# A change to a kernel

A Trainium2 kernel in raw Bass. Each change is traced through the code before it is run; then its result is given, and at the end why.

## The inputs

From the reference program:

~~~python
D_MODEL = 2048
BATCH = 1
SEQ = 256
DEPTH = 1
BRANCH_WIDTH = 1024
N_BRANCH = 3
GLA_HEADS = 4
GLA_DK = 128
GLA_DV = 256
GLA_RANK = 16
GLA_TAU = 16.0
GLA_CHUNK = 64
SWA_Q_HEADS = 16
SWA_KV_HEADS = 2
SWA_HEAD_DIM = 64
SWA_WINDOW = 128
MOBA_HEADS = 8
MOBA_HEAD_DIM = 128
MOBA_BLOCK = 256
MOBA_TOPK = 3
MOBA_Q_CHUNK = 16
DEEPNORM_ALPHA = (2 * DEPTH) ** 0.25
DEEPNORM_BETA = (8 * DEPTH) ** -0.25
LN_EPS = 1e-5
RMS_EPS = 1e-6
IN_SPLITS = (
    GLA_HEADS * GLA_DK, GLA_HEADS * GLA_DK, GLA_HEADS * GLA_DV, GLA_RANK, BRANCH_WIDTH,
    SWA_Q_HEADS * SWA_HEAD_DIM, SWA_KV_HEADS * SWA_HEAD_DIM, SWA_KV_HEADS * SWA_HEAD_DIM, BRANCH_WIDTH,
    MOBA_HEADS * MOBA_HEAD_DIM, MOBA_HEADS * MOBA_HEAD_DIM, MOBA_HEADS * MOBA_HEAD_DIM, BRANCH_WIDTH,
    N_BRANCH * D_MODEL,
)
VALUE_SEGMENTS = (2, 7, 11)
D_IN = sum(IN_SPLITS)
_first_inputs = first_inputs
_narrow_inputs = first_inputs
MIX_WIDTH = D_MODEL
CONV_CH = MIX_WIDTH // 2
CONV_GROUPS = 8
CHUNK = 64
def setup_inputs(seed=0):
    out = dict(first_inputs(seed))
    for name, value in second_inputs(seed + 1).items():
        if name != "x":
            out[name + "_2"] = value
    for name, value in third_inputs(seed + 2).items():
        if name != "x":
            out[name + "_3"] = value
    return out
def setup_inputs(seed=0):
    import zlib
    import numpy as np
    out = dict(_drawn_inputs(seed))
    spreads = {}
    factors = {'swa_sinks': 3.647, 'b_i_3': 6.288}
    for name, (base, spread) in spreads.items():
        noise = np.random.default_rng([zlib.crc32(name.encode()), seed]).standard_normal(out[name].shape)
        drawn = base * np.exp(spread * noise) if base else spread * noise
        out[name] = __import__('jax').numpy.asarray(drawn.astype(out[name].dtype))
    for name, factor in factors.items():
        out[name] = (out[name] * factor).astype(out[name].dtype)
    return out
~~~

## The kernel

This version passes the check below. Parts that the changes do not touch are left out, as marked.

~~~python
import math
from contextlib import ExitStack, contextmanager
import concourse.bass as bass
from concourse import mybir
import numpy as np
F32 = mybir.dt.float32
F32R = mybir.dt.float32r
I32 = mybir.dt.int32
ALU = mybir.AluOpType
ACT = mybir.ActivationFunctionType
AX = mybir.AxisListType.X
ds = bass.ds
P = 128
S = 256
D = 2048
KT = D // P
CH = 2
TW = 512
RING = 4
AHEAD = RING - 1
# ... lines 21 to 62 left out
MERGE = KT // CH + BW // P // CH
# ... lines 64 to 69 left out
    def now(self, sem, k=0):
# ... lines 71 to 73 left out
    def next(self, sem, k=1):
# ... lines 75 to 86 left out
class Section:
    def __init__(self, n, chunks, first, tiles, u0):
        self.n, self.chunks, self.first, self.tiles, self.u0 = n, chunks, first, tuple(tiles), u0
    def more(self, it):
        return it * (2 * self.chunks // RING)
    def chunk(self, u, c):
        return self.first + (u ^ self.u0) * self.chunks + c
    def taken(self, t):
        u = (t + self.u0) % 2
        return u, self.tiles[u] + t // 2 + 1
def plan_weights():
    first = [("aqk", 2), ("av", 2), ("bq", 2), ("bkv", 1), ("cqk", 4), ("cv", 2), ("ag", 2), ("bg", 2),
             ("cg", 2), ("merge", 12), ("wo", 4)]
    second = [("cval", 2), ("cgate", 2), ("qkv", 6), ("z", 2), ("ba", 1), ("wout2", 4),
              ("gu", 2 * D_FF2 // TW), ("down2", 4)]
    third = [("qkm", 3), ("qi", 1), ("vm", 2), ("qkc", 2), ("vc", 1), ("qka", 3), ("va", 2), ("om", 2),
             ("wout3", 4), ("up3", D_FF3 // TW), ("down3", 4)]
    order = first + second + third
    tiles, plan, widths, landed, u0 = [0, 0], {}, [], [], 0
    for name, n in order:
        chunks = {"down2": D_FF2 // P // CH, "down3": D_FF3 // P // CH}.get(name, KT // CH)
        plan[name] = Section(n, chunks, len(widths), tiles, u0)
        total = n * (chunks + BW // P // CH) if name == "merge" else n * chunks
        for c in range(total):
            widths.append(WIDTHS.get(name, TW))
            before = landed[-RING] if len(landed) >= RING else 0
            landed.append(before + 16)
        if name == "merge":
            tiles = [t + n for t in tiles]
        else:
            tiles[u0] += (n + 1) // 2
            tiles[1 - u0] += n // 2
            u0 = (u0 + n) % 2
    return plan, widths, landed
def tiles_of(eng, sec, unroll=False, opens=False):
# ... lines 122 to 135 left out
def build(nc, I, out):
    plan, widths, landed = plan_weights()
    ctx = ExitStack()
    with ctx:
        free = [-(-nc.sbuf_base // 32) * 32]
        def sb(name, shape, dt=F32, at=None):
            if at is None:
                at = free[0]
                free[0] += -(-4 * int(np.prod(shape[1:])) // 32) * 32
            return nc.alloc_sbuf_tensor_at(name, shape, dt, offset=at)
        def sem(name):
            return ctx.enter_context(nc.semaphore(name))
        ring = sb("ring", [P, RING, CH, TW])
# ... lines 149 to 156 stand in the diff
        xtok_r = sb("xtok_r", [P, 2, D], F32R, xtok_at)
        ln_at = free[0]
        ln_gb = sb("ln_gb", [P, 2, D])
        ln_r = sb("ln_r", [P, 2 * D], F32R, ln_at)
        ARENA = 20480
        arena_at = free[0]
        arena = sb("arena", [P, ARENA])
        arena_r = sb("arena_r", [P, ARENA], F32R, arena_at)
        def rounded(name, at, *shape):
            return sb(name, [P, *shape], F32R, arena_at + 4 * at)
        y1_hi, y1_lo = rounded("y1_hi", 10240, 24, S), rounded("y1_lo", 0, 24, S)
        m_hi, m_lo = rounded("m_hi", 16384, KT, S), rounded("m_lo", 6144, KT, S)
        y_hi, y_lo = rounded("y_hi", 4096, KT, S), rounded("y_lo", 0, KT, S)
        h_hi, h_lo = rounded("h_hi", 16384, RING, CH, S), rounded("h_lo", 18432, RING, CH, S)
        ident_r = sb("ident_r", [P, P], F32R)
        ident = ident_r[:].bitcast(F32)
        ones = sb("ones", [P, P])
        upper = sb("upper", [P, S])
        causal = sb("causal", [P, 384])
        band = sb("band", [P, 384])
        causalT = sb("causalT", [P, 384])
        ndist = sb("ndist", [P, 384])
        levels = sb("levels", [P, 7, P])
        colp = sb("colp", [P, 8, R_ALL])
        bmc = sb("bmc", [P, 3, KT])
        small = sb("small", [P, 512])
        alrT = arena[0:G_RANK, 19456:19456 + S]
        gwu = arena[0:G_RANK, 19712:19712 + 512]
        alr_w = arena[:, 4096:4096 + KT * G_RANK].rearrange("p (k c) -> p k c", c=G_RANK)
        alr_hi, alr_lo = rounded("alr_hi", 4352, KT, G_RANK), rounded("alr_lo", 4608, KT, G_RANK)
        ps = ctx.enter_context(nc.psum_tensor("ps", [P, 8, 512], F32))
# ... lines 188 to 208 left out
        w_landed = [sem(f"w_landed{s}") for s in range(RING)]
        hi_ready = [sem(f"hi_ready{s}") for s in range(RING)]
        lo_ready = [sem(f"lo_ready{s}") for s in range(RING)]
        w_used = [sem(f"w_used{s}") for s in range(RING)]
# ... lines 213 to 215 left out
        tile_done = [sem(f"tile_done{u}") for u in range(2)]
        tile_free = [sem(f"tile_free{u}") for u in range(2)]
# ... lines 218 to 221 left out
        dve_order, act_order, pool_order = sem("dve_order"), sem("act_order"), sem("pool_order")
# ... lines 223 to 242 left out
        silu_ready, y_gated, m_split = sem("silu_ready"), sem("y_gated"), sem("m_split")
        logits_ready, logits_used = sem("logits_ready"), sem("logits_used")
        max_ready, exp_done, probs_ready = sem("max_ready"), sem("exp_done"), sem("probs_ready")
        probsT_ready, probsT_out, o_ready, o_used = sem("probsT_ready"), sem("probsT_out"), sem("o_ready"), sem("o_used")
        sq_ready, ss_ready, root_ready = sem("sq_ready"), sem("ss_ready"), sem("root_ready")
# ... lines 248 to 253 stand in the diff
        y1 = area(0, 24, S)
        mergedT = area(6144, KT, S)
        sig = ln_gb[:, 0, 0:4 * S].rearrange("p (a s) -> p a s", a=4)
        mtmp = ln_gb[:, 0, 4 * S:8 * S].rearrange("p (a s) -> p a s", a=4)
        a_qk, a_v = area(6144, 8, S), area(8192, 2, BW)
# ... lines 259 to 268 left out
        y2 = area(0, KT, S)
# ... lines 270 to 277 left out
        l2_sq, l2_rn = xT[:, 0:KT, :], area(12288, 16, S)
# ... lines 279 to 288 left out
        hid = area(0, D_FF3 // P, S)
        f_sg = area(16384, 2, 4, S)
# ... lines 291 to 298 left out
        y3 = area(0, KT, S)
# ... lines 300 to 305 left out
        kif_w = area(11264, KT, W_KIF)
        kif_hi, kif_lo = rounded("kif_hi", 14976, KT, W_KIF), rounded("kif_lo", 18944, KT, W_KIF)
# ... lines 308 to 370 left out
        def _(sp):
# ... lines 372 to 374 left out
            def load(g, more, pieces):
                if g >= RING:
                    sp.wait_ge(lo_ready[g % RING], g // RING + more)
                at = 0
                for src in pieces:
                    sp.dma_start(ring[:, g % RING, :, at:at + src.shape[1]], src.rearrange(row, p=P))\
                      .then_inc(w_landed[g % RING], 16)
                    at += src.shape[1]
            def rows(c):
                return slice(c * CH * P, (c + 1) * CH * P)
            def tile_loads(name, w, col, width=TW, second=None, after=None, order=None):
                sec = plan[name]
                for t, u, it in tiles_of(sp, sec):
                    at = held(col + t * width if second is None else col + (u ^ sec.u0) * second + it * width)
                    for c in range(sec.chunks):
                        load(sec.chunk(u, c), sec.more(it), [w[rows(c if order is None else order[c]), ds(at, width)]])
                        if after is not None and t == 0:
                            after(c)
            def parameters(c):
                if c == RING:
                    sp.wait_ge(table_zeroed, 1)
                if c < RING:
                    return
                for dst, src in params[5 * (c - RING):5 * (c - RING) + 5]:
                    sp.dma_start(dst, src).then_inc(par_landed, 16)
            def piece_loads(name, w, pieces):
                sec = plan[name]
                for c in range(sec.chunks):
                    load(sec.first + c, 0, [w[rows(c), col:col + width] for col, width in pieces])
# ... lines 404 to 414 left out
            with sp.Fori(0, 4) as j:
                for b in range(3):
                    gate_at = held(C_MG + b * D + j * TW)
                    branch_at = held(j * TW)
                    for c in range(MERGE):
                        g, more = sec.first + b * MERGE + c, j * (3 * MERGE // RING)
                        if c < sec.chunks:
                            load(g, more, [w[rows(c), ds(gate_at, TW)]])
                        elif c > sec.chunks:
                            load(g, more, [I["w_branch"][rows(b * (BW // P // CH) + c - sec.chunks), ds(branch_at, TW)]])
# ... lines 425 to 432 left out
            tile_loads("gu", I["w_gate_up_2"], 0, second=D_FF2)
            tile_loads("down2", I["w_down_2"], 0)
            w = I["w_in_3"]
            for col, width, at in ((C_KI, 72, 0), (C_IF, 12, 72)):
                sp.dma_start(kif_w[:, :, at:at + width], w[:, col:col + width].rearrange("(k p) c -> p k c", p=P))\
# ... lines 438 to 447 left out
            tile_loads("up3", I["w_up_3"], 0)
            tile_loads("down3", I["w_down_3"], 0)
            for c in range(4):
                sp.wait_ge(x_cols, 4 * 4 + c + 1)
                sp.dma_start(out.rearrange("(t p) c -> p t c", p=P)[:, :, c * TW:(c + 1) * TW],
                             xtok[:, :, c * TW:(c + 1) * TW]).then_inc(out_written, 16)
# ... lines 454 to 467 left out
        def _(pe):
            n = Count()
            def products(out, left, right, start, stop):
                first = pe.matmul(out, left[0], right[0], start=start, stop=False)
                pe.matmul(out, left[0], right[1], start=False, stop=False)
                return first, pe.matmul(out, left[1], right[0], start=False, stop=stop)
            def chunk(g, more):
                pe.wait_ge(lo_ready[g % RING], g // RING + 1 + more)
            def tile(kind, u, g, more, chunks, src, width, opens=None, side=None):
                for c in range(chunks):
                    s = (g + c) % RING
                    if opens is not None:
                        normed, base = opens
                        if c in (2, 4):
                            transpose_x(range(c + 2, c + 4), normed)
# ... lines 483 to 488 stand in the diff
                            if kind == "F":
                                out, go = ps[:, 2 * u + e // 2, (e % 2) * S:(e % 2) * S + S], go and e % 2 == 0
                                end = end and (e % 2 == 1 or e == width // P - 1)
                                wv = [v[:, s, k, e * P:(e + 1) * P] for v in (w_hi, w_lo)]
                                first, last = products(out, wv, [v[:, k, :] for v in x], go, end)
                            else:
                                out = ps[:, 2 * u + e, 0:width]
                                wv = [v[:, s, k, 0:width] for v in (w_hi, w_lo)]
                                first, last = products(out, [v[:, k, e * P:(e + 1) * P] for v in x], wv, go, end)
                            if k == 0 and e == 0 and g + c > 0:
                                first.then_inc(w_used[(g + c - 1) % RING], 1)
                    if c == chunks - 1:
                        last.then_inc(tile_done[u], 1)
                    if side is not None:
                        next(side)
            def stationary(hi, lo, at=0):
                return lambda c, s: [v[:, at + c * CH:at + (c + 1) * CH, :] for v in (hi, lo)]
            def project(name, kind, src=stationary(x_hi, x_lo), width=TW, side=None):
                sec = plan[name]
# ... lines 508 to 520 stand in the diff
                def src(c, s):
                    pe.wait_ge(y_part, parts(c))
                    return stationary(y_hi, y_lo)(c, s)
                return src
            def project_pieces(name, ops, side=None):
                sec = plan[name]
# ... lines 527 to 529 left out
                pe.wait_ge(tile_free[u], sec.tiles[u])
                for c in range(sec.chunks):
                    g = sec.first + c
                    chunk(g, 0)
                    for k in range(CH):
                        x = [v[:, c * CH + k, :] for v in (x_hi, x_lo)]
                        banks = set()
                        for kind, col, m, bank, at in ops:
                            w = [v[:, g % RING, k, col:col + m] for v in (w_hi, w_lo)]
                            for e in range(1 if kind == "F" else 2):
                                go = c == 0 and k == 0 and bank not in banks
                                end = c == sec.chunks - 1 and k == CH - 1 and (kind, col, e) == closes[bank]
                                if kind == "F":
                                    first, last = products(ps[0:m, bank, at:at + S], w, x, go, end)
                                else:
                                    first, last = products(ps[:, bank, at + e * m:at + e * m + m],
                                                           [v[:, e * P:(e + 1) * P] for v in x], w, go, end)
                                if not banks and k == 0 and g > 0:
                                    first.then_inc(w_used[(g - 1) % RING], 1)
                                banks.add(bank)
                    if c == sec.chunks - 1:
                        last.then_inc(tile_done[u], 1)
# ... lines 552 to 559 left out
            def transpose_x(groups, normed):
                for g in groups:
                    if g % 2 == 0 and normed:
# ... lines 563 to 624 left out
            def inputs_of(A):
                if A.kind == "swa":
                    pe.wait_ge(root_ready, n.next(root_ready, 2))
                    pe.wait_ge(tile_free[plan["bkv"].u0], plan["bkv"].taken(0)[1])
# ... lines 629 to 642 left out
            def taken(name):
                for t in range(plan[name].n):
                    u, count = plan[name].taken(t)
                    pe.wait_ge(tile_free[u], count)
# ... lines 647 to 788 left out
            def square_sums(src, heads, tiles):
                pe.wait_ge(sq_ready, n.next(sq_ready))
                for g in range(heads // 2):
                    if g >= 4:
                        pe.wait_ge(root_ready, n.next(root_ready))
                    for e in range(tiles):
                        v = src[:, 2 * g * tiles:(2 * g + 2) * tiles, :].rearrange("p (h e) s -> p h e s", e=tiles)
                        last = pe.matmul(ps[:, 4 + g % 4, :].rearrange("p (h s) -> p h s", h=2), ones[:], v[:, :, e, :],
                                         start=(e == 0), stop=(e == tiles - 1))
# ... lines 798 to 801 left out
            project_opening("aqk", False)
# ... lines 803 to 809 left out
            for k in range(KT):
                for i, (w, x) in enumerate(((alr_hi, x_hi), (alr_hi, x_lo), (alr_lo, x_hi))):
                    last = pe.matmul(ps[0:G_RANK, 6, 0:S], w[:, k, :], x[:, k, :], start=(k == 0 and i == 0),
                                     stop=(k == KT - 1 and i == 2))
# ... lines 814 to 816 left out
            project("bq", "F", side=side)
            project_pieces("bkv", [("F", 0, P, 0, 0), ("F", P, P, 0, S)], side)
            project("cqk", "F", side=side)
            project("cv", "T", side=side)
            project("ag", "F", side=side)
            project("bg", "F", side=side)
            project("cg", "F", side=side)
            sec = plan["merge"]
            with pe.Fori(0, 4) as j:
                for b in range(3):
                    it, g, more = 3 * j + b, sec.first + b * MERGE, j * (3 * MERGE // RING)
                    gate, branch = sec.u0, 1 - sec.u0
                    pe.wait_ge(tile_free[gate], sec.tiles[gate] + it)
                    tile("F", gate, g, more, sec.chunks, stationary(x_hi, x_lo), TW)
                    pe.wait_ge(tile_free[branch], sec.tiles[branch] + it)
                    pe.wait_ge(y_split, 2 * b + 2)
                    tile("F", branch, g + sec.chunks, more, MERGE - sec.chunks, stationary(y1_hi, y1_lo, 8 * b), TW)
            def merged(c, s):
                pe.wait_ge(m_split, c // 2 + 1)
                return stationary(m_hi, m_lo)(c, s)
            project("wo", "T", merged)
            project_opening("cval")
            project("cgate", "F")
            project("qkv", "F")
            project("z", "F")
# ... lines 842 to 846 left out
            project_pieces("ba", [("F", 0, 16, 0, 0)])
# ... lines 848 to 907 left out
            by_head(0, lambda h: d_tt[:, 2 * h + 1], head(d_vb, 1))
            pe.wait_ge(fac_ready, n.next(fac_ready))
            for h in range(GD_H):
                o = ps[:, 4 + h // 2, (h % 2) * S:(h % 2 + 1) * S]
                pe.matmul(o, d_vn[:, 0, h * P:(h + 1) * P], d_at[:, h, 0:S], start=True, stop=False)
                last = pe.matmul(o[:, P:S], d_vn[:, 1, h * P:(h + 1) * P], d_at[:, h, S:384], start=False, stop=True)
# ... lines 914 to 920 stand in the diff
            project_opening("qkm", side=side)
            project("qi", "F", side=side)
            project("vm", "T", width=384, side=side)
            project("qkc", "F", side=side)
            project("vc", "T", side=side)
            project("qka", "F", side=side)
            project("va", "T", width=384, side=side)
            project("om", "F", width=384, side=side)
            def mixed(c, s):
                pe.wait_ge(y_part, n.now(y_part) + (2, 3, 5, 5, 5, 5, 6, 6)[c])
# ... lines 931 to 937 stand in the diff
        def _(act):
            n = Count()
            def link(ins):
                ins.then_inc(act_order, 1)
                act.wait_ge(act_order, n.next(act_order))
            for c in range(4):
                act.dma_start(xtok[:, :, c * TW:(c + 1) * TW], I["x"].rearrange("(t p) c -> p t c", p=P)[:, :, c * TW:(c + 1) * TW])\
                   .then_inc(x_landed[c], 16)
            def split(g, more=0, rows=None):
                s, width = g % RING, TW
                if isinstance(more, int):
                    g, more = g + more * RING, 0
                    if g >= len(widths):
                        return
                    width = widths[g]
                act.wait_ge(w_landed[s], landed[g] + more * 16)
                if g >= RING:
                    act.wait_ge(w_used[s], g // RING + more)
                last = act.activation(w_hi[:, s, :, 0:width], ring[:, s, :, 0:width], ACT.Copy)
                if rows is not None:
                    last = act.activation(h_hi[:, s], hid[:, rows:rows + CH, :], ACT.Copy)
                last.then_inc(hi_ready[s], 1)
            def splits(sec, u, it, hidden=False, before=None, side=None, every=1):
                for c in range(AHEAD, AHEAD + sec.chunks):
                    if before is not None:
                        before(c - AHEAD)
                    split(sec.chunk(u, c), sec.more(it), c % sec.chunks * CH if hidden else None)
# ... lines 965 to 979 left out
            def prime_hidden(name):
                for c in range(AHEAD):
                    s = (plan[name].first + c) % RING
                    act.activation(h_hi[:, s], hid[:, c * CH:(c + 1) * CH, :], ACT.Copy).then_inc(h_primed_hi, 1)
            def take_x(groups):
                for g in groups:
                    act.wait_ge(xTp_ready, n.next(xTp_ready))
                    act.activation(x_hi[:, 2 * g:2 * g + 2, :].rearrange("p a s -> p (a s)"), ps[:, 4 + g % 4, :], ACT.Copy)\
# ... lines 988 to 991 left out
            def gates(name, dst, func, width=TW):
                sec = plan[name]
                per = width // P
                for t, u, it in tiles_of(act, sec):
                    splits(sec, u, it)
                    act.wait_ge(tile_done[u], sec.tiles[u] + it + 1)
                    act.activation(dst[:, ds(t * per, per), :].rearrange("p a s -> p (a s)"),
                                   ps[:, 2 * u:2 * u + 2, :].rearrange("p a s -> p (a s)")[:, 0:per * S],
                                   func).then_inc(tile_free[u], 1)
            def exp_steps(seq):
# ... lines 1002 to 1006 left out
                for s in range(4 * len(seq) + (8 if late else 6)):
# ... lines 1008 to 1025 left out
                    if s % 4 == 0 and 0 <= g < len(seq):
# ... lines 1027 to 1029 left out
                        for u in range(A.outs):
                            act.wait_ge(probsT_ready, at[probsT_ready] + outs(g) + u + 1)
                            act.activation(A.pT[:, u], ps[:, 6 + u, 0:384], ACT.Copy).then_inc(probsT_out, 1)
# ... lines 1033 to 1083 left out
            def silu_conv(t):
                act.wait_ge(conv3_done, t + 1)
                v = m3_qk[:, 4 * t:4 * t + 4]
                act.activation(v, v, ACT.Silu).then_inc(silu3_done, 1)
# ... lines 1088 to 1091 left out
            def hi_part3(ready, a, b):
                if ready is not None:
                    act.wait_ge(y3_ready, ready)
                act.activation(y_hi[:, a:b], y3[:, a:b], ACT.Copy).then_inc(y3_hi, 1)
# ... lines 1096 to 1125 left out
            def hi_part(p):
# ... lines 1127 to 1129 left out
                act.activation(y1_hi[:, 4 * p:4 * p + 4, :], y1[:, 4 * p:4 * p + 4, :], ACT.Copy).then_inc(y_hi_ready, 1)
# ... lines 1131 to 1143 left out
            def at_start(t):
                taken = opening(None)
                def before(c):
                    if t == 0:
                        taken(c)
                    elif c == 6:
                        act.wait_ge(par_landed, 16 * len(params))
                        act.activation(alr_hi[:], alr_w, ACT.Copy).then_inc(alr_hi_ready, 1)
# ... lines 1152 to 1159 left out
            for name in ("ag", "bg", "cg"):
                for t, u, it in tiles_of(act, plan[name], True):
                    splits(plan[name], u, it, side=side)
                    act.wait_ge(tile_done[u], plan[name].taken(t)[1])
                    if q >= 2:
                        act.wait_ge(y_gated, q - 1)
                    act.activation(gated[:, q % 2].rearrange("p a s -> p (a s)"),
                                   ps[:, 2 * u:2 * u + 2, :].rearrange("p a s -> p (a s)"), ACT.Silu).then_inc(tile_free[u], 1)
# ... lines 1168 to 1171 left out
            with act.Fori(0, 4) as j:
                for b in range(3):
                    g, more = sec.first + b * MERGE + AHEAD, j * (3 * MERGE // RING)
                    for c in range(sec.chunks):
                        if c + AHEAD == sec.chunks - 1:
                            new = g - AHEAD + sec.chunks
                            act.wait_ge(lo_ready[new % RING], new // RING + more)
                            act.dma_start(ring[:, new % RING],
                                          I["w_branch"][b * BW:b * BW + CH * P, ds(j * TW, TW)].rearrange(row, p=P))\
                               .then_inc(w_landed[new % RING], 16)
                        split(g + c, more)
                    act.wait_ge(tile_done[gate], sec.tiles[gate] + 3 * j + b + 1)
                    act.wait_ge(tile_free[branch], sec.tiles[branch] + 3 * j + b)
                    for cb in range(4):
                        last = act.activation(sig[:, cb], ps[:, 2 * gate + cb // 2, (cb % 2) * S:(cb % 2 + 1) * S], ACT.Sigmoid,
                                              bias=bmc[:, b, ds(4 * j + cb, 1)])
                        if cb == 3:
                            last.then_inc(tile_free[gate], 1)
                    for c in range(sec.chunks, MERGE):
                        split(g + c, more)
            act.wait_ge(stage_over, 1)
            load_ln(I["ln_g"], I["ln_b"])
# ... lines 1194 to 1208 stand in the diff
            sec = plan["qkv"]
            before = n.next(vec_ready, 2)
            for t, u, it in tiles_of(act, sec):
                splits(sec, u, it)
                act.wait_ge(tile_done[u], sec.tiles[u] + it + 1)
                act.wait_ge(vec_ready, before - 1 + t)
                act.activation(c_raw[:, u, :, RP:RP + S], ps[:, 2 * u:2 * u + 2, :].rearrange("p a (c s) -> p (a c) s", c=2),
                               ACT.Copy).then_inc(tile_free[u], 1)
            sec = plan["z"]
            for t, u, it in tiles_of(act, sec):
# ... lines 1219 to 1221 left out
                act.activation(v, v, ACT.Silu).then_inc(silu_done, 1)
                act.wait_ge(tile_done[u], sec.tiles[u] + 1)
                act.activation(c_z[:, 4 * t:4 * t + 4, :].rearrange("p a s -> p (a s)"),
                               ps[:, 2 * u:2 * u + 2, :].rearrange("p a s -> p (a s)"), ACT.Silu).then_inc(tile_free[u], 1)
# ... lines 1226 to 1236 left out
            for t in range(8):
                last = act.activation(y2[:, t], c_acc[:, t], ACT.Silu, bias=colp[:, t, R_CLB:R_CLB + 1],
# ... lines 1239 to 1246 left out
            with n.loop(act, 7, {xp_ready: 4}):
                for g in range(4):
                    act.wait_ge(xp_ready, n.next(xp_ready))
                    act.activation(d_xs[:, 4 * g:4 * g + 4].rearrange("p a b -> p (a b)"), ps[:, g, :],
                                   ACT.Copy).then_inc(xs_ready, 1)
# ... lines 1252 to 1258 left out
            hidden_gate("gu", lambda: load_ln(I["ln2_g_2"], I["ln2_b_2"]))
            act.wait_ge(tile_free[1], plan["gu"].tiles[1] + plan["gu"].n // 2)
# ... lines 1261 to 1264 left out
            def third_rows():
# ... lines 1266 to 1268 left out
                act.activation(kif_hi[:], kif_w, ACT.Copy).then_inc(kif_hi_ready, 1)
# ... lines 1270 to 1274 left out
            for t, u, it in tiles_of(act, sec, True):
                splits(sec, u, it, side=side)
                act.wait_ge(tile_done[u], sec.taken(t)[1])
                act.activation(e_gate[:, 3 * t:3 * t + 3, :].rearrange("p a s -> p (a s)"),
                               ps[:, 2 * u:2 * u + 2, :].rearrange("p a s -> p (a s)")[:, 0:3 * S],
                               ACT.Sigmoid).then_inc(tile_free[u], 1)
            hi_part3(3, 9, 12)
            load_ln(I["ln1_g_3"], I["ln1_b_3"])
            root_table()
            pass_by("wout3", unroll=True)
            ln_roots()
            sec = plan["up3"]
# ... lines 1287 to 1296 stand in the diff
            prime_hidden("down3")
            root_table()
            pass_by("down3", hidden=True, unroll=True)
            ln_roots()
        @block.vector
        def _(dve):
            n = Count()
            def link(ins):
                ins.then_inc(dve_order, 1)
                dve.wait_ge(dve_order, n.next(dve_order))
            def tt(o, a, b, op):
                return dve.tensor_tensor(o, a, b, op)
# ... lines 1309 to 1315 left out
            def constants():
# ... lines 1317 to 1342 left out
                link(tsc(ndist[:, P:S], ndist[:, P:S], -float(P), ALU.add))
# ... lines 1344 to 1357 left out
            def split(g, more=0, rows=None):
                s, width = g % RING, TW
                if isinstance(more, int):
                    g, more = g + more * RING, 0
                    if g >= len(widths):
                        return
                    width = widths[g]
                dve.wait_ge(hi_ready[s], g // RING + 1 + more)
                last = tt(w_lo[:, s, :, 0:width], ring[:, s, :, 0:width], w_hi[:, s, :, 0:width].bitcast(F32), ALU.subtract)
                if rows is not None:
                    last = tt(h_lo[:, s], hid[:, rows:rows + CH, :], h_hi[:, s].bitcast(F32), ALU.subtract)
                last.then_inc(lo_ready[s], 1)
            def splits(sec, u, it, hidden=False, before=None, side=None, every=1):
                for c in range(AHEAD, AHEAD + sec.chunks):
                    if before is not None:
                        before(c - AHEAD)
                    split(sec.chunk(u, c), sec.more(it), c % sec.chunks * CH if hidden else None)
# ... lines 1375 to 1391 left out
            def prime_hidden(name, times):
                for c in range(AHEAD):
                    s = (plan[name].first + c) % RING
                    dve.wait_ge(h_primed_hi, AHEAD * times + c + 1)
                    tt(h_lo[:, s], hid[:, c * CH:(c + 1) * CH, :], h_hi[:, s].bitcast(F32), ALU.subtract)\
                        .then_inc(h_primed, 1)
            def take_x(groups):
                for g in groups:
                    dve.wait_ge(xh_ready, n.next(xh_ready))
                    lo, hi = (v[:, 2 * g:2 * g + 2, :].rearrange("p a s -> p (a s)") for v in (x_lo, x_hi))
# ... lines 1402 to 1406 left out
            def take(name, dst, kind, width=TW, before=None, side=None):
                sec = plan[name]
                for t, u, it in tiles_of(dve, sec, before is not None or side is not None):
                    splits(sec, u, it, before=before and before(t), side=side)
                    dve.wait_ge(tile_done[u], sec.tiles[u] + it + 1)
                    if kind == "F":
                        per = width // P
                        dve.tensor_copy(dst[:, ds(t * per, per), :].rearrange("p a s -> p (a s)"),
                                        ps[:, 2 * u:2 * u + 2, :].rearrange("p a s -> p (a s)")[:, 0:per * S])\
                           .then_inc(tile_free[u], 1)
                    else:
                        dve.tensor_copy(dst[:, :, ds(t * width, width)], ps[:, 2 * u:2 * u + 2, 0:width])\
                           .then_inc(tile_free[u], 1)
            def take_narrow(name, m, bank, nar, dst):
                u, count = plan[name].taken(0)
                dve.wait_ge(tile_done[u], count)
                dve.tensor_copy(nar[0:m], ps[0:m, 2 * u + bank, 0:S]).then_inc(narrow_ready, 1)
                dve.wait_ge(narrowT_ready, n.next(narrowT_ready))
                dve.tensor_copy(dst, ps[:, 2 * u + bank, S:S + 2 * m]).then_inc(tile_free[u], 1)
                dve.wait_ge(tile_free[u], count)
            def wait_gates(name):
                for t in range(plan[name].n):
                    u, count = plan[name].taken(t)
                    dve.wait_ge(tile_free[u], count)
            def over():
                dve.sem_inc(stage_over, 1)
            def attention_steps(seq, scale, mask, y):
# ... lines 1434 to 1447 left out
                def lowered(g, u):
# ... lines 1449 to 1455 left out
                    else:
# ... lines 1457 to 1468 left out
                        stt(sm, ps[:, 4 + u, 0:384], scale(A), added, ALU.mult, ALU.add).then_inc(logits_used, 1)
# ... lines 1470 to 1479 left out
                def weights(g, u):
# ... lines 1481 to 1483 left out
                    if A.kind == "diff":
# ... lines 1485 to 1490 left out
                        stt(p0[:, P:384], p1[:, P:384], r[:, 3:4], p0[:, P:384], ALU.mult, ALU.add).then_inc(probs_ready, 1)
# ... lines 1492 to 1537 left out
            def layer_norm(name, hidden=False):
                sec = plan[name]
                for t, u, it in tiles_of(dve, sec, True):
                    splits(sec, u, it, hidden)
                    dve.wait_ge(tile_done[u], sec.tiles[u] + it + 1)
                    xv = xtok[:, :, t * TW:(t + 1) * TW]
                    stt(xv, xv, ALPHA, ps[:, 2 * u:2 * u + 2, :], ALU.mult, ALU.add).then_inc(tile_free[u], 1)
                    dve.wait_ge(tile_free[u], sec.tiles[u] + it + 1)
# ... lines 1546 to 1558 left out
            def third_mixers():
# ... lines 1560 to 1588 left out
                dve.tensor_reduce(lam[:, 0:2], lam_prod, AX, ALU.add).then_inc(lam_sum, 1)
# ... lines 1590 to 1682 left out
            def conv_step(t, k):
                sec = plan["qkm"]
                u, count = sec.taken(t)
                dve.wait_ge(tile_free[u], count)
# ... lines 1687 to 1701 left out
            def first_mixers():
# ... lines 1703 to 1783 left out
                u, count = plan["bkv"].taken(0)
                dve.wait_ge(kv_turned, 1)
                dve.tensor_copy(s_kd[:].rearrange("p a s -> p (a s)"), ps[:, 2 * u + 1, :])
                dve.tensor_copy(s_v[:].rearrange("p a s -> p (a s)"), ps[:, 2 * u, 0:S]).then_inc(tile_free[u], 1)
# ... lines 1788 to 1827 left out
            take("aqk", a_qk, "F", before=at_start)
# ... lines 1829 to 1836 left out
            u, count = plan["bkv"].taken(0)
            side = first_mixers()
            take("av", a_v, "T", side=side)
            take("bq", s_q, "F", side=side)
            pass_by("bkv", side=side, every=2)
            dve.wait_ge(tile_done[u], count)
# ... lines 1843 to 1847 left out
            take("cqk", m_qk, "F", side=side)
            take("cv", m_v, "T", side=side)
            q = 0
            for name in ("ag", "bg", "cg"):
                for t, u, it in tiles_of(dve, plan[name], True):
                    splits(plan[name], u, it, side=side)
                    dve.wait_ge(tile_free[u], plan[name].taken(t)[1])
# ... lines 1855 to 1862 left out
            with n.loop(dve, 4, {dve_order: 3, m_split: 1}) as j:
                for b in range(3):
                    for c in range(MERGE):
                        split(sec.first + b * MERGE + c + AHEAD, j * (3 * MERGE // RING))
                    dve.wait_ge(tile_done[branch], sec.tiles[branch] + 3 * j + b + 1)
                    dve.wait_ge(tile_free[gate], sec.tiles[gate] + 3 * j + b + 1)
# ... lines 1869 to 1871 left out
                    md = mergedT[:, ds(4 * j, 4), :].rearrange("p a s -> p (a s)")
                    tt(md if b == 0 else mt, sg, up, ALU.mult).then_inc(tile_free[branch], 1)
                    dve.wait_ge(tile_free[branch], sec.tiles[branch] + 3 * j + b + 1)
                    if b:
                        link(tt(md, md, mt, ALU.add))
                hi, lo = (v[:, ds(4 * j, 4), :].rearrange("p a s -> p (a s)") for v in (m_hi, m_lo))
                link(dve.tensor_copy(hi, md))
                tt(lo, md, hi.bitcast(F32), ALU.subtract).then_inc(m_split, 1)
# ... lines 1880 to 1894 stand in the diff
                dve.wait_ge(tile_done[u], sec.tiles[u] + it + 1)
                dve.tensor_copy(c_h[:, 4 * t:4 * t + 4, HP:HP + S],
                                ps[:, 2 * u:2 * u + 2, :].rearrange("p a (c s) -> p (a c) s", c=2))\
                   .then_inc(tile_free[u], 1)
            for k in range(SHORT_W):
                link(dve.tensor_copy(scw[:, k, :].rearrange("p (a t) -> p a t", a=3),
# ... lines 1901 to 1907 left out
            def wide_conv(t):
                before = n.now(wide_order, 2 * CONV_W)
                for k in range(CONV_W):
                    for e in range(2):
                        acc = c_acc[:, ds(t + e, 1), :].rearrange("p a s -> p (a s)")
                        win = c_h[:, ds(t + e, 1), k:k + S].rearrange("p a s -> p (a s)")
                        tap, bias = (colp[:, ds(t + e, 1), r:r + 1].rearrange("p a s -> p (a s)")
                                     for r in (R_DWW + k, R_DWB))
                        if k == 0:
                            last = tsc(acc, win, tap, ALU.mult, bias, ALU.add)
                        else:
                            dve.wait_ge(wide_order, before + 2 * (k - 1) + e + 1)
                            last = stt(acc, win, tap, acc, ALU.mult, ALU.add)
# ... lines 1921 to 1926 left out
            with n.loop(dve, sec.n // 2, {dve_order: 2 * 3, wide_order: 2 * CONV_W}) as i:
                wide = wide_conv(2 * i)
                for t, u in ((2 * i, sec.u0), (2 * i + 1, 1 - sec.u0)):
                    for c in range(AHEAD, AHEAD + sec.chunks):
                        split(sec.chunk(u, c), sec.more(i))
                        next(wide)
                    if u != sec.u0:
                        next(wide, None)
                    dve.wait_ge(tile_free[u], sec.tiles[u] + i + 1)
                    for k in range(SHORT_W):
                        for c in range(4):
                            o = c_qkv[:, ds(4 * t + c, 1), :].rearrange("p a s -> p (a s)")
                            r = c_raw[:, u, c, k:k + S]
                            wk = scw[:, k, ds(4 * t + c, 1)]
                            last = tsc(o, r, wk, ALU.mult) if k == 0 else stt(o, r, wk, o, ALU.mult, ALU.add)
# ... lines 1942 to 1945 left out
            wide = wide_conv(6)
            for t, u, it in tiles_of(dve, plan["z"]):
                for c in range(AHEAD, AHEAD + plan["z"].chunks):
                    split(plan["z"].chunk(u, c))
                    next(wide)
            next(wide, None)
# ... lines 1952 to 1957 left out
            link(tt(t_x, t_ba[:, :, 8:16], gdndt.unsqueeze(1).to_broadcast([P, 2, 8]), ALU.add))
            stt(t_e, t_x, -1.0, t_x, ALU.mult, ALU.min).then_inc(vec_ready, 1)
            dve.wait_ge(act_ready, n.next(act_ready))
            link(stt(t_x, t_x, 0.0, t_e, ALU.max, ALU.add))
# ... lines 1962 to 1982 left out
            for h in range(GD_H):
                b, dt, db = 2 + 3 * (h % 2), d_dt[:, h % 2], d_db[:, h % 2]
                dve.wait_ge(mm_ready, n.next(mm_ready))
                stt(dt[:, 0:S], ps[:, b, 0:S], t_gc[:, 0, h:h + 1], causalT[:, 0:S], ALU.subtract, ALU.add)
                stt(dt[:, S:384], ps[:, b, P:S], t_gc[:, 1, h:h + 1], causalT[:, S:384], ALU.subtract, ALU.add)\
# ... lines 1988 to 2001 left out
            with n.loop(dve, 7, {yp_ready: 4, inv_ready: 4}) as lv:
                for g in range(4):
                    mk = levels[:, ds(lv, 1), :].to_broadcast([P, 4, P])
# ... lines 2005 to 2034 left out
            hidden_up("gu")
# ... lines 2036 to 2040 left out
            for t, u, it in tiles_of(dve, sec, True):
                splits(sec, u, it, before=opening(t), side=side if t else None)
                dve.wait_ge(tile_done[u], sec.taken(t)[1])
                dve.tensor_copy(e_raw[:, u, :, RP:RP + S],
                                ps[:, 2 * u:2 * u + 2, :].rearrange("p a (c s) -> p (a c) s", c=2)).then_inc(tile_free[u], 1)
            take("qi", i_q, "F", side=side)
            take("vm", m3_v, "T", 384, side=side)
            take("qkc", c3_qk, "F", side=side)
            take("vc", c3_v, "T", side=side)
            take("qka", a3_qk, "F", side=side)
            take("va", a3_v, "T", 384, side=side)
            sec = plan["om"]
            for t, u, it in tiles_of(dve, sec, True):
                splits(sec, u, it, side=side)
                dve.wait_ge(tile_free[u], sec.taken(t)[1])
                v = y3[:, 6 + 3 * t:9 + 3 * t]
                tt(v, v, e_gate[:, 3 * t:3 * t + 3], ALU.mult).then_inc(y3_ready, 1)
            lo_part3(6, 9, 12)
# ... lines 2059 to 2064 stand in the diff
            normed_cols(3)
_INS = [
    "x", "w_in", "gla_w_up", "gla_b", "gla_norm_g", "swa_sinks", "b_merge", "w_branch", "w_o", "ln_g", "ln_b", "w_in_2",
    "conv_dw_w_2", "conv_dw_b_2", "conv_ln_g_2", "conv_ln_b_2", "gdn_conv_w_2", "gdn_A_log_2",
    "gdn_dt_bias_2", "gdn_norm_w_2", "w_out_2", "ln1_g_2", "ln1_b_2", "w_gate_up_2", "w_down_2", "ln2_g_2",
    "ln2_b_2", "w_in_3", "conv_m_3", "b_i_3", "b_f_3", "m_norm_g_3", "lam_q1_3", "lam_k1_3", "lam_q2_3", "lam_k2_3",
# ... lines 2071 to 2091 left out
~~~

## The check

Each version is built for the chip and then run in the instruction-level simulator with its race detector on. The run must end, and the outputs must be finite and agree with the reference within bounds. A version can fail by a data race, a semaphore race, a deadlock, NaN or inf, wrong values, a read of memory that it has not written, or a refusal by the build. The simulator fills memory that was never written with NaN and refuses most reads of bytes that still belong to an earlier tile. The race detector takes semaphore waits and drains, with what follows from them, as order. Queue order serves between TensorE's matmuls and transposes, except in the row-tile case below; on another engine it does not order a compute instruction's write after an earlier compute instruction's read, whatever the distance. It also counts as data races, when nothing orders them, two engines on one PSUM bank and 32-partition quadrant, reads included; two matmuls from different row tiles of one tiling mode into one bank and quadrant; and two Pool instructions in which different Q7 cores both read or both write the same 16 partitions, the cores being counted from each operand's start partition. A wait on an engine's compute instruction covers its earlier compute instructions. Most reads of SBUF or PSUM bytes last written under another tensor's name are refused, padding included.

## Change 1, to the kernel above

~~~diff
--- before.py
+++ after.py
@@ -149,8 +149,8 @@
         w_hi = sb("w_hi", [P, RING, CH, TW], F32R)
         w_lo = sb("w_lo", [P, RING, CH, TW], F32R)
         xT_at = free[0]
-        x_hi = sb("x_hi", [P, KT, S], F32R)
-        x_lo = sb("x_lo", [P, KT, S], F32R)
+        x_both = sb("x_both", [P, 2, KT, S], F32R)
+        x_hi, x_lo = x_both[:, 0], x_both[:, 1]
         xT = sb("xT", [P, 2 * KT, S], at=xT_at)
         xtok_at = free[0]
         xtok = sb("xtok", [P, 2, D])
@@ -248,6 +248,7 @@
         mm_ready, mm_used, vec_ready, act_ready = sem("mm_ready"), sem("mm_used"), sem("vec_ready"), sem("act_ready")
         fac_ready, fac_used = sem("fac_ready"), sem("fac_used")
         lam_landed, hid_ready = sem("lam_landed"), sem("hid_ready")
+        cross_out, gate_silu = sem("cross_out"), sem("gate_silu")
         conv_ready, silu_done, wide_order = sem("conv_ready"), sem("silu_done"), sem("wide_order")
         lm_ready, xp_ready, xs_ready, yp_ready, inv_ready = (sem(k) for k in (
             "lm_ready", "xp_ready", "xs_ready", "yp_ready", "inv_ready"))
@@ -483,6 +484,19 @@
                         pe.wait_ge(xTp_used, base + c + 1)
                     chunk(g + c, more)
                     x = src(c, s)
+                    if kind == "wide":
+                        for k in range(CH):
+                            for e in range(width // P):
+                                wv = [v[:, s, k, e * P:(e + 1) * P] for v in (w_hi, w_lo)]
+                                first = pe.matmul(ps[:, 4 * u + e, :].rearrange("p (h s) -> p h s", h=2), wv[0],
+                                                  x_both[:, :, c * CH + k, :], start=(c == 0 and k == 0), stop=False)
+                                last = pe.matmul(ps[:, 4 * u + e, 0:S], wv[1], x_hi[:, c * CH + k, :], start=False,
+                                                 stop=(c == chunks - 1 and k == CH - 1))
+                                if k == 0 and e == 0:
+                                    first.then_inc(w_used[(g + c - 1) % RING], 1)
+                        if c == chunks - 1:
+                            last.then_inc(tile_done[u], 1)
+                        continue
                     for k in range(CH):
                         for e in range(width // P if kind == "F" else 2):
                             go, end = c == 0 and k == 0, c == chunks - 1 and k == CH - 1
@@ -508,13 +522,13 @@
                 for t, u, it in tiles_of(pe, sec, side is not None):
                     pe.wait_ge(tile_free[u], sec.tiles[u] + it)
                     tile(kind, u, sec.chunk(u, 0), sec.more(it), sec.chunks, src, width, side=side)
-            def project_opening(name, normed=True, side=None):
+            def project_opening(name, normed=True, side=None, kind="F"):
                 sec, base = plan[name], n.now(xTp_used)
                 transpose_x(range(4), normed)
                 for t, u, it in tiles_of(pe, sec, side is not None, opens=True):
                     first = isinstance(t, int) and t == 0
                     pe.wait_ge(tile_free[u], sec.tiles[u] + it)
-                    tile("F", u, sec.chunk(u, 0), sec.more(it), sec.chunks, stationary(x_hi, x_lo), TW,
+                    tile(kind, u, sec.chunk(u, 0), sec.more(it), sec.chunks, stationary(x_hi, x_lo), TW,
                          (normed, base) if first else None, None if first else side)
             def in_parts(parts):
                 n.now(y_part, 5)
@@ -914,7 +928,7 @@
             last.then_inc(mm_ready, 1)
             square_sums(d_sq, GD_H, 1)
             project("wout2", "T", in_parts(lambda c: 1 if c < 4 else c - 2))
-            project_opening("gu")
+            project_opening("gu", kind="wide")
             pe.wait_ge(h_primed, AHEAD)
             project("down2", "T", hidden)
             side = third_mixers()
@@ -931,7 +945,7 @@
                 at = MIXED[c] * CH
                 return [v[:, at:at + CH, :] for v in (y_hi, y_lo)]
             project("wout3", "T", mixed)
-            project_opening("up3")
+            project_opening("up3", kind="wide")
             pe.wait_ge(h_primed, 2 * AHEAD)
             project("down3", "T", hidden)
         @block.scalar
@@ -1194,15 +1208,19 @@
             root_table()
             pass_by("wo", unroll=True)
             ln_roots()
+            def cross_half(u):
+                act.activation(f_sg[:, u], ps[:, 4 * u:4 * u + 4, S:2 * S], ACT.Copy).then_inc(cross_out, 1)
             def hidden_gate(name, then):
                 sec = plan[name]
                 for t, u, it in tiles_of(act, sec, opens=True):
                     splits(sec, u, it, before=opening(t, then))
+                    act.wait_ge(tile_done[u], sec.tiles[u] + it + 1)
                     if u == 0:
-                        act.wait_ge(tile_done[0], sec.tiles[0] + it + 1)
                         act.wait_ge(tile_free[1], sec.tiles[1] + it)
-                        act.activation(f_sg[:, 0].rearrange("p a s -> p (a s)"),
-                                       ps[:, 0:2, :].rearrange("p a s -> p (a s)"), ACT.Silu).then_inc(tile_free[0], 1)
+                    cross_half(u)
+                    if u == 0:
+                        act.wait_ge(tile_free[0], sec.tiles[0] + it + 1)
+                        act.activation(f_sg[:, 0], f_sg[:, 0], ACT.Silu).then_inc(gate_silu, 1)
             for t, u, it in tiles_of(act, plan["cval"], True):
                 splits(plan["cval"], u, it, before=opening(t))
             gates("cgate", c_acc, ACT.Sigmoid)
@@ -1287,10 +1305,10 @@
             for t, u, it in tiles_of(act, sec, opens=True):
                 splits(sec, u, it, before=opening(t, lambda: load_ln(I["ln2_g_3"], I["ln2_b_3"])))
                 act.wait_ge(tile_done[u], sec.tiles[u] + it + 1)
+                cross_half(u)
                 v = f_sg[:, u].rearrange("p a s -> p (a s)")
-                act.activation(v, ps[:, 2 * u:2 * u + 2, :].rearrange("p a s -> p (a s)"), ACT.Relu)\
-                   .then_inc(tile_free[u], 1)
                 act.wait_ge(tile_free[u], sec.tiles[u] + it + 1)
+                link(act.activation(v, v, ACT.Relu))
                 act.activation(hid[:, ds(4 * t, 4), :].rearrange("p a s -> p (a s)"), v, ACT.Square)\
                    .then_inc(hid_ready, 1)
             act.wait_ge(hid_ready, sec.n)
@@ -1880,15 +1898,20 @@
                 n.now(m_split, 1)
             over()
             layer_norm("wo")
+            def whole(u, count):
+                dve.wait_ge(cross_out, count)
+                return tt(f_sg[:, u], ps[:, 4 * u:4 * u + 4, 0:S], f_sg[:, u], ALU.add)
             def hidden_up(name):
                 sec = plan[name]
                 for t, u, it in tiles_of(dve, sec, opens=True):
                     splits(sec, u, it, before=opening(t))
-                    if u == 1:
-                        dve.wait_ge(tile_done[1], sec.tiles[1] + it + 1)
-                        dve.wait_ge(tile_free[0], sec.tiles[0] + it + 1)
-                        tt(hid[:, ds(4 * it, 4), :].rearrange("p a s -> p (a s)"), f_sg[:, 0].rearrange("p a s -> p (a s)"),
-                           ps[:, 2:4, :].rearrange("p a s -> p (a s)"), ALU.mult).then_inc(tile_free[1], 1)
+                    halves = whole(u, 2 * it + u + 1)
+                    if u == 0:
+                        halves.then_inc(tile_free[0], 1)
+                    else:
+                        link(halves)
+                        dve.wait_ge(gate_silu, it + 1)
+                        tt(hid[:, ds(4 * it, 4), :], f_sg[:, 0], f_sg[:, 1], ALU.mult).then_inc(tile_free[1], 1)
             sec = plan["cval"]
             for t, u, it in tiles_of(dve, sec, True):
                 splits(sec, u, it, before=opening(t))
@@ -2059,6 +2082,7 @@
             layer_norm("wout3")
             for t, u, it in tiles_of(dve, plan["up3"], opens=True):
                 splits(plan["up3"], u, it, before=opening(t))
+                whole(u, plan["gu"].n + t + 1).then_inc(tile_free[u], 1)
             prime_hidden("down3", 1)
             layer_norm("down3", hidden=True)
             normed_cols(2)
~~~

### Trace

1. The hunks, in order.
 - Allocation: `x_both` [P,2,KT,S] replaces the two tensors; `x_hi`, `x_lo` become its halves.
 - Semaphores: `cross_out` and `gate_silu` are added.
 - PE `tile`: a "wide" branch writes banks 4u..4u+3, increments `w_used` and `tile_done[u]`.
 - `project_opening`: takes a `kind`; "gu" and "up3" use "wide".
 - ACT: `cross_half(u)` writes `f_sg[:, u]`; `hidden_gate` is rebuilt; up3 adds a linked Relu.
 - DVE: `whole(u, count)` is added; `hidden_up` uses it with a `link`; up3 gains a `whole` per tile.

2. Allocation. Before: 2 × 16·256 floats. After: 2·16·256 floats in one tensor. `xT` at `xT_at` has 32 rows, so the bytes match. The users slice as `v[:, k, :]`, which an AP accepts. The growth is zero.

3. Is the wide arithmetic right? The first matmul puts w_hi·x_hi in columns 0..255 and w_hi·x_lo in columns 256..511 of bank 4u+e. The second adds w_lo·x_hi to columns 0..255. The sum of the halves is the three products of `products`. The output is 512 fp32, exactly one bank, which the Trainium skill (PSUM page) gives as the limit. `start` is set only at c=0,k=0 on the full-bank matmul, which sets bits for all 512 columns; later matmuls add. `stop` comes only on columns 0..255, and per the skill `last_mm` has no observable effect on hardware. This closes.

4. Which u opens each section? u0 flips at odd n. bkv(1) gives 1; ba(1) gives 0, so gu has u0=0. down2 keeps 0. qkm(3) gives 1, qi(1) gives 0, vc(1) gives 1, qka(3) gives 0, so up3 has u0=0. The opening tile uses banks 0..3, and the transposes use 4..7 (`ps[:, 4 + g % 4, :]`). Tile 1 writes 4..7 after tile 0 waited `xTp_used, base + c + 1` for c=0..7, i.e. all eight groups were taken. No clash.

5. Does opening tile 0 overwrite banks 2 and 3 while wout2's tile 3 (u=1) is still being read? PE waits only `tile_free[0]`, but the transposes of normed x come first, and a norm over all 2048 columns needs every `stt(xv, ..., ps[:, 2*u:2*u+2, :])` done. The wait itself is in left-out lines, but it carries the same x dependency. Toward down2: its tile 0 waits the last `tile_free[0]`, which covers banks 0..3; its tile 1 follows on PE. This closes.

6. `w_used`: the wide branch increments at k=0,e=0, once per chunk, as the old one did under `g + c > 0`. `w_used` stays balanced. `tile_done[u]` goes once per tile.

7. `f_sg` in gu, first pair, it=0. ACT waits `tile_done[0]`, `tile_free[1] >= tiles[1]`, copies the cross half, and `cross_out`=1. DVE waits `cross_out >= 2*0+0+1`, adds in place, increments `tile_free[0]`. ACT waits that, runs Silu, `gate_silu`=1. For u=1: `cross_out`=2, DVE waits 2. Next pair: ACT's wait on `tile_free[1] >= tiles[1]+1` follows the DVE multiply that read both halves. WAR closes for `f_sg[:,0]` and `f_sg[:,1]`. ACT and DVE reads of one bank are ordered by `cross_out`.

8. Do the waits form a cycle? Apart from the opening tile's `before=opening(t)` calls, DVE's splits for tile t need only `hi_ready`; ACT finishes its splits for t before waiting. PE's tile t+2 needs `tile_free[u]`, given by DVE's `whole` or multiply. No cycle.

9. `f_sg` (16384..18431) lies over `h_hi`. Before priming, ACT waits `tile_free[1] >= plan["gu"].tiles[1] + n//2`, the last multiply; in up3 it waits `hid_ready, sec.n`. This closes.

10. Operands. `tt(f_sg[:, u], ps[:, 4*u:4*u+4, 0:S], f_sg[:, u])` has [P,4,256] on all three, with one PSUM input, legal on VectorE. ACT reads four banks at S..2S and writes SBUF. These are legal.

11. `link(halves)` in `hidden_up`: does its count hold in every trip? `link` is `ins.then_inc(dve_order, 1)` then `dve.wait_ge(dve_order, n.next(dve_order))`. `n` is a Python count, so `next` gives one value per time the body is traced. The loop is `tiles_of(dve, sec, opens=True)`, without `unroll`. The body of `tiles_of` is left out. The printed callers show what it yields: `first = isinstance(t, int) and t == 0` in `project_opening` says that t is not always an int, and `hid[:, ds(4 * t, 4), :]` takes a run-time t. So the opening pair is peeled and the others run in a hardware loop traced once.

12. How does other code count `link` in such loops? Merge: `with n.loop(dve, 4, {dve_order: 3, m_split: 1})`, where the body has exactly three links (b=1, b=2, the copy). The qkv loop: `n.loop(dve, sec.n // 2, {dve_order: 2 * 3, ...})`. Some other sections, as `layer_norm`, pass `True` to unroll. The new link has neither `n.loop` nor unrolling.

13. By hand. Let dve_order be K just before the peeled pair's `whole(1)`. Peeled pair: `whole(1)` then makes K+1, wait K+1: right. Loop trip 1: increment to K+2, wait K+2: right. Loop trip 2: the wait is still K+2, met already, while `whole(1)` is in flight. Next is `gate_silu >= it+1`: ACT's Silu follows `whole(0)` and says nothing of `whole(1)`. Then `tt(hid..., f_sg[:, 0], f_sg[:, 1], ALU.mult)` reads `f_sg[:, 1]` which `whole(1)` writes. The skill's VectorE page says that the DRAIN does not make a same-engine read-after-write safe without a semaphore. Nothing orders the pair. A middle and the last trip are alike.

14. Is there a second loop trip? D_FF2 is left out; n is `2 * D_FF2 // TW`, and no second trip would need n below 6, D_FF2 below 1536, less than D_MODEL, which is improbable for a hidden width.

15. The same in ACT's up3: `link(act.activation(v, v, ACT.Relu))` in `tiles_of(act, sec, opens=True)`. The body holds two tiles with waits A+1, A+2 fixed; from trip 2 on both are met early, and `ACT.Square` reads v while Relu may be writing it. The removed code had `tile_free[u]`, raised by the Relu itself and waited with a run-time `it`, in that place. After the loops `n` also lags both order semaphores, so later links pass early as well.

16. Could it be reported otherwise? The stale waits are met by increments long finished, so no wait is ambiguous at that point; nothing blocks, since the semaphores only run ahead. Values might even come right in the simulator, but the detector would see the unordered access.

17. Weighing. The PSUM layout, counts of `cross_out` and `gate_silu`, and space all hold. The first fault met is in gu's second hardware-loop trip: the multiply reads `f_sg[:, 1]` unordered with `whole(1)`, on every schedule. The up3 Relu/Square pair comes later. A data race is forecast; the remaining doubt is the hidden body of `tiles_of`.

Verdict before the run: it fails with a data race (chance of passing: 12 in 100).

### Result

The version failed with a data race.

~~~text
RaceCondition: Single-core race (core 0)
READ(arena_58) without proper synchronization with prior op WRITE(arena_58) which is DVE instruction #1566, but this READ is only synchronized with DVE instructions through #1562.
Prior Instruction I-22643 : DVE TensorTensor wait:S[cross_out]>=R[DVE_tmp_22640] out=[dt.float32@arena_58_set+17408:[[20480, 128], [1, 1024]]] in=[dt.float32@ps_set+2048:[[4096, 128], [512, 4], [1, 256]], dt.float32@arena_58_set+17408:[[20480, 128], [1, 1024]]] op=AluOpType.add  update:S[dve_order]++1
Current Instruction I-22648 : DVE TensorTensor out=[dt.float32@arena_58_set:R[DVE_tmp_22653][[20480, 128], [1, 1024]]] in=[dt.float32@arena_58_set+16384:[[20480, 128], [1, 1024]], dt.float32@arena_58_set+17408:[[20480, 128], [1, 1024]]] op=AluOpType.mult  update:S[tile_free1]++1
~~~

## Trying a fix

Steps 13 and 15 found it. DVE #1566 is `whole(1)`: `ps_set+2048` is bank 4, `arena_58_set+17408` is `f_sg[:, 1]`. I-22648 is the multiply, covered only through #1562. Both fixed `link` waits need run-time counts on semaphores of their own.

~~~diff
--- before.py
+++ after.py
@@ -250,4 +250,5 @@
         lam_landed, hid_ready = sem("lam_landed"), sem("hid_ready")
         cross_out, gate_silu = sem("cross_out"), sem("gate_silu")
+        up_whole, relu_done = sem("up_whole"), sem("relu_done")
         conv_ready, silu_done, wide_order = sem("conv_ready"), sem("silu_done"), sem("wide_order")
         lm_ready, xp_ready, xs_ready, yp_ready, inv_ready = (sem(k) for k in (
@@ -1309,5 +1310,6 @@
                 v = f_sg[:, u].rearrange("p a s -> p (a s)")
                 act.wait_ge(tile_free[u], sec.tiles[u] + it + 1)
-                link(act.activation(v, v, ACT.Relu))
+                act.activation(v, v, ACT.Relu).then_inc(relu_done, 1)
+                act.wait_ge(relu_done, t + 1)
                 act.activation(hid[:, ds(4 * t, 4), :].rearrange("p a s -> p (a s)"), v, ACT.Square)\
                    .then_inc(hid_ready, 1)
@@ -1910,5 +1912,6 @@
                         halves.then_inc(tile_free[0], 1)
                     else:
-                        link(halves)
+                        halves.then_inc(up_whole, 1)
+                        dve.wait_ge(up_whole, it + 1)
                         dve.wait_ge(gate_silu, it + 1)
                         tt(hid[:, ds(4 * it, 4), :], f_sg[:, 0], f_sg[:, 1], ALU.mult).then_inc(tile_free[1], 1)
~~~

`up_whole` rises once per pair and is waited at `it + 1`; `relu_done` rises once per up3 tile and is waited at `t + 1`, so every trip waits for its own write. The Relu wait also covers the previous tile's Square before `f_sg[:, u]` is rewritten. `dve_order` and `act_order` match their Python counts again. Two more semaphores are needed, and their total rests on left-out lines. Up3 and the final values have not yet been reached, so a later fault may still be hidden. Chance of passing: 85 in 100.

The patched version passed the check.

The run confirms that the run-time waits on `up_whole` and `relu_done` close both pairs and that the check's outputs agree; the patched version was not run on a chip. It cures the fault, orders no more than the two `link` calls were meant to, and gives up no part of the wide matmuls. The two hunks that replace a `link` were run together, so neither is proven alone. The printed lines show no other place to mend.

## Why change 1 failed

The deciding rule is from the code: a trace-time count, waited in a run-time loop, holds only for the trips that it was counted for. With it goes the Trainium skill's VectorE page, which says that the DRAIN does not make a same-engine read after a write safe; the check takes only semaphore waits and drains, with what follows from them, as order there. Before the change no such pair stood in `hidden_up`: the multiply took its second operand from PSUM, and its waits on `tile_done[1]` and `tile_free[0]` grew with `it`.

That page measured on trn2 stale reads where the next op started at a just-written tile's tail. This multiply reads from the start, and whether it would read stale values on a chip was not measured.

The trace in hindsight. Steps 11 to 13 decided it. Step 15's Relu/Square pair was not reached by the failing run; it is likely a second fault, and the patched version no longer has it. Step 15's remark "so later links pass early as well" also follows from the printed `link` and `Count` calls: the surplus increments stay in the semaphore, so a later link's wait is met before its own increment, unless a left-out line corrects the count. The failing run stopped before any such link, and the patched version has no `link` in either loop, so neither run tests it. Steps 5, 11 and 14 rested on left-out lines (the norm's waits, `tiles_of`, `D_FF2`). The failing run settles the last two: the loop is run-time and makes more than one trip.

To carry over. When a helper that waits on a Python-side count is put into a section walked by a run-time loop, check that the wait's value grows each trip by that semaphore's increments in the trip (as `it + 1` does for one increment) or that the loop is declared through `n.loop` with that semaphore's increments per trip.
